# A change to a kernel

A Trainium2 kernel in raw Bass. Each change is traced through the code before it is run; then its result is given, and at the end why.

## The inputs

From the reference program:

~~~python
D_MODEL = 1024
BATCH = 1
SEQ = 256
DEPTH = 1
MIX_WIDTH = D_MODEL
MLA_WIDTH = MIX_WIDTH // 2
RET_WIDTH = MIX_WIDTH - MLA_WIDTH
MLA_HEADS = 4
MLA_NOPE_DIM = 128
MLA_ROPE_DIM = 64
MLA_QK_DIM = MLA_NOPE_DIM + MLA_ROPE_DIM
MLA_V_DIM = MLA_WIDTH // MLA_HEADS
MLA_Q_RANK = 256
MLA_KV_RANK = 128
Q_BLOCK = 128
RET_HEADS = 4
RET_HEAD_DIM = RET_WIDTH // RET_HEADS
RET_CHUNK = 128
MEM_TOKENS = 256
CROSS_HEADS = 4
CROSS_HEAD_DIM = D_MODEL // CROSS_HEADS
N_GROUPS = 4
EXPERTS_PER_GROUP = 8
N_EXPERTS = N_GROUPS * EXPERTS_PER_GROUP
TOP_K = 2
EXPERT_FF = 256
ROPE_BASE = 10000.0
EPS = 1e-6
NEG_INF = -1e30
IN_SPLITS = (MLA_Q_RANK, MLA_KV_RANK, MLA_ROPE_DIM, RET_WIDTH, RET_WIDTH, RET_WIDTH, RET_WIDTH)
IN_COLS = sum(IN_SPLITS)
D_RNN = D_MODEL
RG_HEADS = 4
RG_BLOCK = D_RNN // RG_HEADS
RG_C = 8.0
CONV4_WIDTH = 4
D_CONV = D_MODEL
CONV3_WIDTH = 3
D_FF = ((8 * D_MODEL + 3 * 256 - 1) // (3 * 256)) * 256
PLE_DIM = 256
W_IN = sum(IN_SPLITS_2)
def setup_inputs(seed=0):
    out = dict(first_inputs(seed))
    for name, value in second_inputs(seed + 1).items():
        if name != "x":
            out[name + "_2"] = value
    return out
def setup_inputs(seed=0):
    import zlib
    import numpy as np
    out = dict(_drawn_inputs(seed))
    spreads = {}
    factors = {'mla_q_norm_g': 7.698,
     'mla_kv_norm_g': 8.0,
     'mla_q_qk_g': 8.0,
     'mla_k_qk_g': 8.0,
     'ret_gn_g': 12.741,
     'cross_norm_g': 8.0,
     'mem_norm_g': 4.609,
     'cross_q_qk_g': 4.7,
     'cross_k_qk_g': 5.085,
     'b_rg_r_2': 200.0,
     'b_rg_i_2': 200.0,
     'g_ple_2': 200.0,
     'moe_norm_g': 8.0,
     'router_b_group': 8.0,
     'router_b_expert': 8.0,
     'g_mix_2': 8.0,
     'conv4_b_2': 64.0,
     'w_rg_r_2': 64.0,
     'w_rg_i_2': 38.0,
     'lru_lambda_2': 50.064,
     'g_ffn_2': 47.667,
     'p_2': 8.0,
     'conv4_w_2': 8.0,
     'w_ple_gate_2': 8.0,
     'w_ple_2': 8.0}
    for name, (base, spread) in spreads.items():
        noise = np.random.default_rng([zlib.crc32(name.encode()), seed]).standard_normal(out[name].shape)
        drawn = base * np.exp(spread * noise) if base else spread * noise
        out[name] = __import__('jax').numpy.asarray(drawn.astype(out[name].dtype))
    for name, factor in factors.items():
        out[name] = (out[name] * factor).astype(out[name].dtype)
    return out
~~~

## The kernel

This version passes the check below. Parts that the changes do not touch are left out, as marked.

~~~python
from contextlib import ExitStack
import numpy as np
import concourse.bass as bass
from concourse import mybir
F32 = mybir.dt.float32
F32R = mybir.dt.float32r
I32 = mybir.dt.int32
ALU = mybir.AluOpType
ACT = mybir.ActivationFunctionType
AX = mybir.AxisListType.X
P = 128
D = 1024
T = 2
KD = D // P
EPS = 1e-6
SLOT = 2048
RING = 3
# ... lines 18 to 20 left out
GROUPS, PER_GROUP = 4, 8
EXPERTS = GROUPS * PER_GROUP
FF = 256
D_FF = 2816
STEPS_FFN = D_FF // FF
STRIP = 32
QUAD = P // STRIP
QUADS = EXPERTS // QUAD
QUAD_UNITS = 3 * QUAD
# ... lines 30 to 35 left out
def constants():
    ident = np.eye(P, dtype=np.float32)
# ... lines 38 to 48 left out
    first = np.broadcast_to(np.arange(PER_GROUP, 0, -1), (P, PER_GROUP))
# ... lines 50 to 66 left out
def program(nc, a, out, ctx):
    def sb(name, shape, dt=F32):
        return ctx.enter_context(nc.sbuf_tensor(name, shape, dt))
    sems = {}
    def sem(name):
        if name not in sems:
            sems[name] = ctx.enter_context(nc.semaphore(name))
        return sems[name]
    bank = [ctx.enter_context(nc.psum_tensor(f"bank{b}", [P, 512], F32)) for b in range(8)]
# ... lines 76 to 79 left out
    stage = sb("stage", [P, RING, SLOT])
    split_memory, (w_hi, w_lo) = parts(("w_hi", [P, RING, SLOT], F32R), ("w_lo", [P, RING, SLOT], F32R))
# ... lines 82 to 84 left out
    zeros, ones, before_it = (sb(n, [P, P], F32R) for n in ("zeros", "ones", "before_it"))
    xs = sb("xs", [P, T, D])
# ... lines 87 to 94 left out
    slot_of = sb("slot_of", [P, T, P])
# ... lines 96 to 101 left out
    ident = const[:, 0:P]
# ... lines 103 to 109 left out
    norm_g = sb("norm_g", [P, 7, KD])
    ret_g = sb("ret_g", [P, HEADS])
    MEM_G, ATTN_G, CROSS_G, MOE_G, MIX_G, FFN_G, PLE_G, RET_G = range(8)
    def gain_of(gain, k):
        return ret_g[:, k - HEADS:k - HEADS + 1] if gain == RET_G else norm_g[:, gain, k:k + 1]
    gather_g = sb("gather_g", [P, KD])
# ... lines 116 to 146 left out
    hidden = sb("hidden", [P, T, FF])
# ... lines 148 to 159 left out
        at = taken[0]
# ... lines 161 to 189 left out
    q_crossT = turned[:, 0:2048].rearrange("p (j t) -> p j t", j=KD)
    c_scores = share1.rearrange("p (t h m) -> p t h m", t=T, h=HEADS)
# ... lines 192 to 197 stand in the diff
    xpad = rb("xpad", [P, 2, 259])
# ... lines 199 to 207 left out
    recurrent_memory.close()
# ... lines 209 to 215 stand in the diff
    chosen = eb("chosen", [P, T * EXPERTS], F32R)
    hot_rank = eb("hot_rank", [P, T, EXPERTS])
    counts = eb("counts", [P, EXPERTS])
    token_gates = eb("token_gates", [P, T, EXPERTS, 2])
    slot_gates = eb("slot_gates", [P, QUADS, 2])
    left_gates = eb("left_gates", [P, T, EXPERTS])
    x_sums, gate_scale = eb("x_sums", [P, T, 2]), eb("gate_scale", [P, T])
    over_n, over_i = eb("over_n", [P, 2]), eb("over_i", [P, 2], I32)
    eb("unused2", [P, 198])
# ... lines 225 to 231 stand in the diff
        return w.rearrange("(k p) n -> p k n", k=KD)[:, 4 * h:4 * h + 4, c0:c0 + n], 4 * n
    w_in, w_kv = a["w_in"][0], a["cross_w_kv"][0]
    before = []
# ... lines 235 to 246 left out
    U_OUT = len(before)
    U_CQ, U_CO = U_OUT + 4, U_OUT + 8
# ... lines 249 to 251 left out
    U_MOE = len(before)
    U_HEADS = U_MOE
    HEAD_GROUPS = (0, 1, 3, 4, None, 2, None, 5, 6)
    RX, GELU, C_CONV, X_CONV, RG_R, B_CONV, RG_I, G_R, G_C = range(9)
    UNITS_HEAD = len(HEAD_GROUPS)
    U_OUT2 = U_HEADS + UNITS_HEAD * HEADS
    U_FFN = U_OUT2 + 4
    FFN_BASE = U_FFN
    U_GATE = FFN_BASE + 3 * STEPS_FFN
    U_END = U_GATE + 4
# ... lines 262 to 276 left out
    class Stream:
# ... lines 278 to 287 left out
        def landings(self, u, per, i, pairs_only=False):
            n = 16 * self.uses(u, pairs_only)
            return i * (16 * self.uses(u + per, pairs_only) - n) + n if per and u + per < len(self.places) else n
        def last_in_slot(self, u):
            return max((v for v in range(u) if self.places[v] == self.places[u]), default=None)
    main = Stream([u % RING for u in range(U_END)], swiglu_pairs(FFN_BASE, STEPS_FFN))
    hi_ready, lo_ready, unit_done = main.hi_ready, main.lo_ready, main.unit_done
# ... lines 295 to 297 left out
    def load_unit(sp, src, cols, u0, st=main):
        slot_free(sp, st, u0)
        s = st.places[u0]
        dst = st.slot(u0)[:, 0:cols]
        if len(src.shape) == 3:
            dst = dst.rearrange("p (k n) -> p k n", k=src.shape[1])
        sp.dma_start(dst, src).then_inc(st.landed[s], 16)
    def load_both(sp, gate, up, u0, st=main):
# ... lines 306 to 308 left out
        for dst, src, landed in ((st.slot(u0)[:, 0:half], gate, st.landed), (st.slot(u0)[:, half:SLOT], up, st.up_landed)):
# ... lines 310 to 318 left out
    def chunk_of(v, c):
        return v.rearrange("p (k n) -> p k n", k=2)[:, :, 512 * c:512 * c + 512]
    def split_hi(act, cols, u0, per=0, i=0, st=main):
        s, src = u0 % RING, st.slot(u0)
        act.wait_ge(st.landed[st.places[u0]], st.landings(u0, per, i))
        if u0 >= RING:
            act.wait_ge(st.unit_done, count(u0 - RING + 1, per, i))
        if u0 in st.pairs:
            nc.scalar.activation(beside(w_hi, s, 0), of_both(st, u0, 0), ACT.Copy).then_inc(st.half_ready, 1)
            act.wait_ge(st.up_landed[st.places[u0]], st.landings(u0, per, i, pairs_only=True))
            nc.scalar.activation(beside(w_hi, s, 1), of_both(st, u0, 1), ACT.Copy).then_inc(st.hi_ready, 1)
            return
        half = cols // 2
        nc.scalar.activation(w_hi[:, s, 0:half], src[:, 0:half], ACT.Copy).then_inc(st.half_ready, 1)
        nc.scalar.activation(w_hi[:, s, half:cols], src[:, half:cols], ACT.Copy).then_inc(st.hi_ready, 1)
    def split_lo(dve, cols, u0, per=0, i=0, st=main):
        s, src = u0 % RING, st.slot(u0)
        half = cols // 2
        if u0 in st.pairs:
            dve.wait_ge(st.half_ready, count(u0 + 1, per, i))
            nc.vector.tensor_tensor(beside(w_lo, s, 0), of_both(st, u0, 0), beside(w_hi, s, 0).bitcast(F32), ALU.subtract)
            dve.wait_ge(st.hi_ready, count(u0 + 1, per, i))
            nc.vector.tensor_tensor(beside(w_lo, s, 1), of_both(st, u0, 1), beside(w_hi, s, 1).bitcast(F32),
                                    ALU.subtract).then_inc(st.lo_ready, 1)
            return
        dve.wait_ge(st.half_ready, count(u0 + 1, per, i))
        nc.vector.tensor_tensor(w_lo[:, s, 0:half], src[:, 0:half], w_hi[:, s, 0:half].bitcast(F32), ALU.subtract)
        dve.wait_ge(st.hi_ready, count(u0 + 1, per, i))
        nc.vector.tensor_tensor(w_lo[:, s, half:cols], src[:, half:cols], w_hi[:, s, half:cols].bitcast(F32),
                                ALU.subtract).then_inc(st.lo_ready, 1)
    def half_hi(act, u0, n, st=main):
        s, half = u0 % RING, cols_of(u0) // 2
        if n == 0:
            act.wait_ge(st.landed[st.places[u0]], st.landings(u0, 0, 0))
            act.wait_ge(st.unit_done, u0 - RING + 1)
        at = slice(half * n, half * n + half)
        nc.scalar.activation(w_hi[:, s, at], st.slot(u0)[:, at], ACT.Copy).then_inc(st.hi_ready if n else st.half_ready, 1)
# ... lines 356 to 358 left out
    def half_lo(dve, u0, n, st=main):
        s, half = u0 % RING, cols_of(u0) // 2
        at = slice(half * n, half * n + half)
        dve.wait_ge(st.hi_ready if n else st.half_ready, u0 + 1)
        ins = nc.vector.tensor_tensor(w_lo[:, s, at], st.slot(u0)[:, at], w_hi[:, s, at].bitcast(F32), ALU.subtract)
        if n:
            ins.then_inc(st.lo_ready, 1)
# ... lines 366 to 369 left out
    quarter_signal = (sem("quarter_hi"), main.half_ready, sem("quarter_hi"), main.hi_ready)
    def quarter_hi(u0, q):
        at = quarter(u0, q)
        nc.scalar.activation(w_hi[at], stage[at], ACT.Copy).then_inc(quarter_signal[q], 1)
    def quarter_hi_ready(eng, u0, q):
        eng.wait_ge(quarter_signal[q], (2 * u0 + 1, u0 + 1, 2 * u0 + 2, u0 + 1)[q])
    def quarter_lo(dve, u0, q):
        at = quarter(u0, q)
        quarter_hi_ready(dve, u0, q)
        nc.vector.tensor_tensor(w_lo[at], stage[at], w_hi[at].bitcast(F32), ALU.subtract)\
# ... lines 380 to 387 stand in the diff
        return i % QUAD_UNITS // QUAD
# ... lines 389 to 396 stand in the diff
    def unit_read(eng, i):
        eng.wait_ge(sem(UNITS_DONE[kind_of(i)]), (2 if kind_of(i) == 2 else 1) * QUAD * (i // QUAD_UNITS + 1))
# ... lines 399 to 411 left out
    where, b = {}, 7
    for name in products:
        name, b = name if isinstance(name, tuple) else (name, 4 + (b + 1) % 4)
        where[name] = b, sum(at == b for at, _ in where.values())
# ... lines 416 to 422 left out
    def fills(ins, name):
        ins.then_inc(filled[where[name][0] - 4], 1)
    def product(eng, name):
        b, g = where[name]
        eng.wait_ge(filled[b - 4], g + 1)
        return bank[b]
    def frees(ins, name):
        ins.then_inc(freed[where[name][0] - 4], 1)
    def been_read(eng, name):
        b, g = where[name]
        eng.wait_ge(freed[b - 4], g + 1)
# ... lines 434 to 478 left out
    NORMS = ("mem", "attn", "crossq", "moe", "mix", "ffn", "ple", "final")
    ROW_SUMS = ("kc", "lat", "k", "q", "qc")
    ROW_ROOTS = ("kc", "lat", "k", "gn", "q", "qc")
    def nth(names, name):
        return names.index(name) + 1
# ... lines 484 to 488 left out
    def high_ready(eng, name, n):
        eng.wait_ge(sem("xT_hi"), 4 * TURNED.index(name) + nth(TURN_ORDER.get(name, range(4)), n))
    def at_k(name, k):
        return (k + 4) % KD if name in SHIFTED else k
    def copy_half(eng, name, j, dst, scale):
        b = product(eng, name)
        return nc.scalar.activation(dst, b[:, 256 * j:256 * j + 256], ACT.Copy, scale=scale)
# ... lines 496 to 501 stand in the diff
        eng.wait_ge(sem("over_known"), 1)
        return eng.value_load(over_i[0:1, 0:1], min_val=0, max_val=1)
    def routing(dve, then):
        tt, ts, stt = nc.vector.tensor_tensor, nc.vector.tensor_scalar, nc.vector.scalar_tensor_tensor
# ... lines 506 to 523 left out
        equal, hot1, weights, hot1_mine = (field(n) for n in range(4))
# ... lines 525 to 555 left out
        def differences():
# ... lines 557 to 559 left out
            tt(by_row(flat_of(diffs)), by_row(flat_of(logits)), across(best_logit), ALU.subtract).then_inc(sem("route_diffs"), 1)
        def number_slots():
            dve.wait_ge(sem("experts_chosen"), 1)
# ... lines 563 to 569 stand in the diff
                .then_inc(sem("slots_filled"), 1)
        def scale_gates():
            dve.wait_ge(sem("norm_half"), nth(NORMS, "moe"))
            then(tt(gate_scale[:], half_rstd[:], rstd[:], ALU.mult))
        def weigh():
# ... lines 575 to 586 left out
            then(tt(group_sum, group_sum, gate_scale[:], ALU.mult))
# ... lines 588 to 594 stand in the diff
        return choose, differences, number_slots, keep_counts, fill_slots, scale_gates, weigh, count_overflow
    END_FIRST, END_SECOND = slice(512, 768), slice(768, D)
    def store(eng, t, at):
        eng.dma_start(out[0].rearrange("(t p) d -> p t d", p=P)[:, t, at], embed[:, t, at]).then_inc(sem("stored"), 16)
    block = ctx.enter_context(nc.Block())
    @block.sync
    def _(sp):
        def memory(c):
            at = slice(512 * c, 512 * c + 512)
            sp.dma_start(xs[:, :, at], a["mem"][0].rearrange("(t p) d -> p t d", p=P)[:, :, at]).then_inc(sem(f"mem_loaded{c}"), 16)
        def first_unit(k, n, landed):
            sp.dma_start(stage[:, 0, 512 * k:512 * (k + n)].rearrange("p (k n) -> p k n", k=n), before[0][0][:, k:k + n])\
                .then_inc(landed, 16)
        def expert(w, k):
            return a[w][0].rearrange("e (p k) n -> e p (k n)", k=k)
# ... lines 610 to 616 stand in the diff
        first_unit(1, 1, main.up_landed[1])
        first_unit(2, 2, main.up_landed[0])
        load_unit(sp, *before[1], 1)
        load_unit(sp, *before[2], 2)
        sp.dma_start(x[:], a["x"][0].rearrange("(t p) d -> p t d", p=P)).then_inc(sem("x_loaded"), 16)
        for u in range(3, U_MOE):
            load_unit(sp, *before[u], u)
# ... lines 624 to 630 stand in the diff
                load_both(sp, *both_of(e, half), u0, st)
            def step(i):
# ... lines 633 to 635 left out
                load_unit(sp, down_of(i), 2048, base + n + 4, st=st)
            both(0, 0, base)
            both(0, 1, base + 1)
            for i in range(steps - 1):
# ... lines 640 to 685 stand in the diff
        down2 = a["w_down_2"][0].rearrange("(c p k) n -> c p (k n)", k=2, p=P)
        swiglu_loads(lambda c, half: [gu2[:, 4 * half:4 * half + 4, w, bass.ds(c * FF, FF)] for w in range(2)],
                     lambda c: down2[bass.ds(c, 1)].rearrange("c p n -> p (c n)"), FFN_BASE, STEPS_FFN)
        for n, unit in enumerate(last):
            load_unit(sp, *unit, U_GATE + n)
        for n, (t, at) in enumerate(((0, slice(0, 512)), (0, slice(512, D)), (1, slice(0, 512)), (1, END_SECOND))):
# ... lines 692 to 695 left out
    def _(pool):
        nc.gpsimd.memset(one_col[:], 1.0).then_inc(sem("ones_set"), 1)
        pool.wait_ge(sem("x_loaded"), 16)
        for dst, src in small_loads:
# ... lines 700 to 706 left out
        pool.dma_start(p_in[:], a["p_2"][0, 0].rearrange("(t p) n -> p t n", p=P)).then_inc(sem("last_loaded"), 16)
        pool.wait_ge(sem("x_rnn"), 2)
        pool.dma_start(fin_g[:], row(a["g_final_2"]).to_broadcast([P, D])).then_inc(sem("last_loaded"), 16)
    @block.scalar
    def _(act):
        for dst, src in first_loads:
# ... lines 713 to 723 left out
        def root(dst, src, inverse_ready, n=1):
# ... lines 725 to 731 left out
            nc.scalar.activation(junk[:, 0], src[:, 0], ACT.Square, accum_out=sums[:, 0:1]).then_inc(sem("norm_sums"), 1)
# ... lines 733 to 760 left out
        def copy_to(dst, name, rows=P, **kw):
# ... lines 762 to 842 left out
        def wide_copy(c, u, dst, name=None):
# ... lines 844 to 869 left out
        def keys_values(w, dst, chunks=range(2)):
# ... lines 871 to 966 left out
        root(head_rstd[:, 0:8], head_inv[:, 0:8], "row_inverse", nth(ROW_ROOTS, "qc")).then_inc(sem("row_rstd"), 1)
# ... lines 968 to 985 left out
        frees(copy_to(p_turned[:], "pT"), "pT")
        splits_to(U_CO + 4)
# ... lines 988 to 1000 stand in the diff
        act.wait_ge(sem("biased_ready"), 1)
# ... lines 1002 to 1007 stand in the diff
        def swiglu(name, base, steps, scale_of):
            def tanhs(e):
                act.wait_ge(unit_done, up_done(base, e))
                for t in range(T):
                    nc.scalar.activation(silu_t[:, t], columns_bank(e, t)[:, 0:FF], ACT.Tanh, scale=scale_of(t)).then_inc(sem(name + "_tanh"), 1)
            def high(e, to=aT_hi):
                act.wait_ge(sem(name + "_turned"), e + 1)
                nc.scalar.activation(flat3(to[:, 0:2]), bank[6][:, :], ACT.Copy).then_inc(sem(name + "_aT_hi"), 1)
# ... lines 1016 to 1030 left out
        def expert_quad(q):
            act.wait_ge(sem("slots_turned"), q + 1)
            nc.scalar.activation(token_now[:].rearrange("p t s -> p (t s)"), bank[7][:, 2 * P:4 * P], ACT.Copy).then_inc(sem("token_now"), 1)
            nc.scalar.activation(slot_gates[:, q], bank[7][:, 0:2], ACT.Copy).then_inc(sem("slot_gates"), 1)
            act.wait_ge(sem("slot_gates"), q + 1)
            act.wait_ge(sem("ups_done"), QUAD * (q + 1))
            nc.scalar.activation(silu_t[:, 0], bank[6][:, 0:FF], ACT.Tanh, scale=slot_gates[:, q, 1:2]).then_inc(sem("expert_tanh"), 1)
            act.wait_ge(sem("expert_turned"), q + 1)
            nc.scalar.activation(hiddenT[:].rearrange("p k s -> p (k s)"), bank[7][:, 0:2 * P], ACT.Copy).then_inc(sem("hidden_copied"), 1)
            for c in range(2):
                act.wait_ge(sem("downs_done"), QUAD * (2 * q + c + 1))
                nc.scalar.activation(y_hi[:, c], bank[4 + c][:, :], ACT.Copy).then_inc(sem("expert_y_hi"), 1)
        def embed_copies(t):
            for c in range(2):
                act.wait_ge(sem("embed_filled"), 2 * t + c + 1)
                nc.scalar.activation(embed[:, t, 512 * c:512 * c + 512], bank[EMBED_BANKS[c]][:, :], ACT.Copy).then_inc(sem("embed_copied"), 1)
        for q in range(QUADS):
            if q == QUADS - 1:
                over_flag = overflow(act)
            expert_quad(q)
# ... lines 1051 to 1062 stand in the diff
                for t in range(T):
                    nc.scalar.activation(silu_t[:, t], bank[4 + t][:, 0:FF], ACT.Tanh, scale=half_rstd[:, t:t + 1]).then_inc(sem("over_tanh"), 1)
# ... lines 1065 to 1077 stand in the diff
        mix_squares(1, 1).then_inc(sem("norm_sums"), 1)
        warm_up(ACT.Sqrt)
        roots("mix")
        act.wait_ge(sem("ups_done"), QUAD * QUADS)
        split_hi(act, SLOT, U_HEADS + C_CONV)
        with act.Fori(0, HEADS) as h:
            def unit(j):
                split_hi(act, 512 if j in (RG_R, RG_I) else SLOT, U_HEADS + j, UNITS_HEAD, h)
            def done(j):
                act.wait_ge(unit_done, h * UNITS_HEAD + (U_HEADS + j + 1))
            def blocks(b):
# ... lines 1089 to 1091 left out
            nc.scalar.activation(rx_hi[:], rx[:].rearrange("p f t -> p (f t)"), ACT.Copy).then_inc(sem("rx_hi"), 1)
# ... lines 1093 to 1097 left out
            nc.scalar.activation(c_in[:], bank[2][:, :], ACT.Copy).then_inc(sem("c_copied"), 1)
# ... lines 1099 to 1102 left out
            for f in range(2):
                nc.scalar.activation(r_tanh[:, f], blocks(bank[7])[:, f], ACT.Tanh, scale=0.5,
                                     bias=half_br[:, bass.ds(h * 2 + f, 1)]).then_inc(sem("r_tanh"), 1)
# ... lines 1106 to 1152 left out
            nc.scalar.activation(ple_gate[:, t, at], x[:, t, at], ACT.Square, accum_out=total).then_inc(sem("norm_sums"), 1)
# ... lines 1154 to 1166 left out
        act.wait_ge(sem("norm_sums"), len(NORMS) + 3)
# ... lines 1168 to 1173 left out
        nc.scalar.activation(last, last, ACT.Copy, scale=inverse[:, 1:2]).then_inc(sem("result_half"), 1)
# ... lines 1175 to 1177 left out
    def _(dve):
# ... lines 1179 to 1188 left out
        tt, ts, stt = nc.vector.tensor_tensor, nc.vector.tensor_scalar, nc.vector.scalar_tensor_tensor
# ... lines 1190 to 1220 left out
        def rope(src, dst, lo, hi, ta, tb, heads=HEADS):
# ... lines 1222 to 1490 left out
            tt(dst, dst, pair(C_CO + 1)[t][:, :], ALU.add).then_inc(sem("x_cross"), 1)
            dve.wait_ge(sem("x_cross"), 2 + t)
# ... lines 1493 to 1502 left out
        tt(sums[:], x_sums[:, :, 0], x_sums[:, :, 1], ALU.add).then_inc(sem("norm_sums"), 1)
# ... lines 1504 to 1553 left out
        def expert_quad(q):
# ... lines 1555 to 1558 left out
            stt(silu_g[:, 0], silu_t[:, 0], 1.0, bank[6][:, 0:FF], ALU.add, ALU.mult).then_inc(sem("expert_silu"), 1)
            dve.wait_ge(sem("expert_silu"), q + 1)
            stt(hidden[:, 0], bank[6][:, FF:2 * FF], slot_gates[:, q, 0:1], silu_g[:, 0], ALU.mult, ALU.mult).then_inc(sem("expert_hidden"), 1)
            if q < QUADS - 1:
                gather_scaled(q + 1)
            for c in range(2):
                dve.wait_ge(sem("expert_y_hi"), 2 * q + c + 1)
                tt(y_lo[:, c], bank[4 + c][:, :], y_hi[:, c].bitcast(F32), ALU.subtract).then_inc(sem("expert_y_lo"), 1)
        def add_returned(returned, signal):
            for n in range(4):
                dve.wait_ge(sem(returned), n + 1)
                dst = x[:, n % 2, 512 * (n // 2):512 * (n // 2) + 512]
                tt(dst, dst, bank[n][:, :], ALU.add).then_inc(sem(signal), 1)
        for q in range(QUADS):
# ... lines 1573 to 1585 stand in the diff
                    dve.wait_ge(sem("over_tanh"), e * 2 + (t + 1))
                    stt(silu_g[:, t], silu_t[:, t], 1.0, bank[4 + t][:, 0:FF], ALU.add, ALU.mult).then_inc(sem("over_silu"), 1)
                for t in range(T):
                    dve.wait_ge(sem("over_silu"), e * 2 + (t + 1))
                    stt(hidden[:, t], bank[4 + t][:, FF:2 * FF], left_gates[:, t, bass.ds(e, 1)], silu_g[:, t], ALU.mult, ALU.mult)\
# ... lines 1591 to 1598 stand in the diff
        inverse_of(inverse[:], sums[:], D, "norm_sums", nth(NORMS, "mix"), "norm_inverse")
        dve.wait_ge(sem("norm_rstd"), nth(NORMS, "mix"))
        nc.vector.tensor_copy(row_wide, rstd[:].unsqueeze(2).to_broadcast([P, T, P])).then_inc(sem("row_wide"), 1)
        halves("mix")
# ... lines 1603 to 1607 left out
        ins = tt(scale_row2, scale_row, scale_row, ALU.mult)
        frees(ins, "scales")
        been_read(dve, "scales")
        with dve.Fori(0, HEADS) as h:
# ... lines 1612 to 1618 left out
            def done(j):
                dve.wait_ge(unit_done, h * UNITS_HEAD + (U_HEADS + j + 1))
# ... lines 1621 to 1724 left out
            dve.wait_ge(sem("norm_sums"), len(NORMS) + 1)
# ... lines 1726 to 1737 left out
        end_squares(0, right, result_sums[:, 0, 1:2]).then_inc(sem("norm_sums"), 1)
# ... lines 1739 to 1741 left out
        for at in (left, right):
# ... lines 1743 to 1746 left out
        dve.wait_ge(sem("norm_sums"), len(NORMS) + 2)
# ... lines 1748 to 1750 left out
        end_squares(1, END_SECOND, end_sums[:, 1:2]).then_inc(sem("norm_sums"), 1)
# ... lines 1752 to 1759 left out
    def _(pe):
        mm = nc.tensor.matmul
# ... lines 1762 to 1773 left out
        def transpose(o, src):
            return nc.tensor.transpose(o, src, ident)
# ... lines 1776 to 1849 left out
        def turn(name, src, waits, pairs=range(4)):
            for s, n in waits:
                pe.wait_ge(sem(s), n)
            view = src[:].rearrange("p t (k q) -> p t k q", k=KD)
            for n in pairs:
                b = to_fill(pe, f"{name}{n}")
                for j in range(2):
                    for t in range(T):
                        ins = transpose(b[:, 256 * j + P * t:256 * j + P * t + P], view[:, t, 2 * n + j])
                fills(ins, f"{name}{n}")
# ... lines 1860 to 2112 left out
        def last_columns(t, before={}):
# ... lines 2114 to 2123 left out
        def turn_tile(t):
            pe.wait_ge(sem("x_cross"), 2 + t)
# ... lines 2126 to 2130 left out
        def route_tile(t, ks):
            if ks[0] == 0:
                to_fill(pe, f"router{t}")
            for k in ks:
                ins = mm(bank[where[f"router{t}"][0]][:, 0:CHOICES], raw_turned[:, k, P * t:P * t + P], r_w[:, k],
                         start=k == 0, stop=k == KD - 1)
            if ks[-1] == KD - 1:
                fills(ins, f"router{t}")
        early, late = range(0, KD // 2), range(KD // 2, KD)
        pe.wait_ge(lo_ready, U_CO + 4)
# ... lines 2141 to 2143 left out
        def first_products():
            been_read(pe, "moe0")
            been_read(pe, "moe1")
            for t in range(T):
                route_tile(t, early)
        last_columns(1, before={1: lambda: turn_tile(0), 3: first_products}).then_inc(unit_done, 1)
        def waiting(n):
# ... lines 2151 to 2175 stand in the diff
            units = [QUAD_UNITS * q + QUAD * kind + j for j in range(QUAD)]
            units_here(pe, q, kind)
            for k in range(KD):
                if kind == 0 and k % 4 == 0:
                    pe.wait_ge(sem("rows_ready"), 2 * q + k // 4 + 1)
                for j, i in enumerate(units):
                    ins = mm(bank[6][strip(j), FF * kind:FF * kind + FF], xg[:, k, strip(j)], expert_unit(i)[:, FF * k:FF * k + FF],
                             start=k == 0, stop=k == KD - 1)
                    if k == KD - 1:
                        ins.then_inc(sem(UNITS_DONE[kind]), 1)
# ... lines 2186 to 2192 stand in the diff
            for t in range(T):
                ins = transpose(bank[7][:, 2 * P + P * t:2 * P + P * t + P], slot_of[:, t])
# ... lines 2195 to 2201 left out
        def down(q):
            units = [QUAD_UNITS * q + QUAD * 2 + j for j in range(QUAD)]
            units_here(pe, q, 2)
# ... lines 2205 to 2210 stand in the diff
                        ins = mm(bank[4 + c][strip(j), :], hiddenT[:, k, strip(j)], expert_unit(i)[:, at:at + 512], start=k == 0, stop=k == 1)
                        if k == 1:
                            ins.then_inc(sem("downs_done"), 1)
        def bring_back(q):
            pe.wait_ge(sem("token_now"), q + 1)
            for c in range(2):
# ... lines 2217 to 2219 left out
                pe.wait_ge(sem("expert_y_lo"), 2 * q + c + 1)
                for t in range(T):
# ... lines 2222 to 2227 stand in the diff
            else:
                pe.wait_ge(sem("ple_loaded"), 16)
                been_read(pe, "pT")
# ... lines 2231 to 2236 left out
        for q in range(QUADS):
# ... lines 2238 to 2243 left out
            if q == QUADS - 1:
                pe.wait_ge(sem("embed_copied"), 4)
# ... lines 2246 to 2256 stand in the diff
            ins.then_inc(sem("over_started"), 1)
# ... lines 2258 to 2264 stand in the diff
                ins.then_inc(sem("over_columns"), 1)
                pe.wait_ge(sem("over_hidden"), e * 2 + 2)
                view = hidden[:].rearrange("p t (q k) -> p t k q", k=2)
# ... lines 2268 to 2270 left out
                ins.then_inc(sem("over_turned"), 1)
# ... lines 2272 to 2282 left out
        def swiglu(name, base, steps):
            def columns_of(half, u0, per, i, before={}):
                pe.wait_ge(lo_ready, count(u0 + 1, per, i))
# ... lines 2286 to 2329 left out
            def step(i, first=False, final=False):
# ... lines 2331 to 2338 left out
                else:
                    down(i - 1, base + 1, 3, i, first=first)
                    turn_hidden(i)
            step(1, first=True)
            with pe.Fori(2, steps - 1) as i:
# ... lines 2344 to 2351 stand in the diff
            for t in range(T):
                ins = transpose(b[:, P * t:P * t + P], row_wide[:, t])
# ... lines 2354 to 2364 stand in the diff
                            turn_scales()
# ... lines 2366 to 2383 left out
            def block_diagonal(j, b):
                pe.wait_ge(lo_ready, h * UNITS_HEAD + (U_HEADS + j + 1))
# ... lines 2386 to 2403 left out
        head(0, first=True)
# ... lines 2405 to 2413 left out
        def gate_tile(o, t, c, half, first=0):
# ... lines 2415 to 2454 left out
~~~

## The check

Each version is built for the chip and then run in the instruction-level simulator with its race detector on. The run must end, and the outputs must be finite and agree with the reference within bounds. A version can fail by a data race, a semaphore race, a deadlock, NaN or inf, wrong values, a read of memory that it has not written, or a refusal by the build. The simulator fills memory that was never written with NaN and refuses most reads of bytes that still belong to an earlier tile. The race detector takes semaphore waits and drains, with what follows from them, as order. Queue order serves between TensorE's matmuls and transposes, except in the row-tile case below; on another engine it does not order a compute instruction's write after an earlier compute instruction's read, whatever the distance. It also counts as data races, when nothing orders them, two engines on one PSUM bank and 32-partition quadrant, reads included; two matmuls from different row tiles of one tiling mode into one bank and quadrant; and two Pool instructions in which different Q7 cores both read or both write the same 16 partitions, the cores being counted from each operand's start partition. A wait on an engine's compute instruction covers its earlier compute instructions. Most reads of SBUF or PSUM bytes last written under another tensor's name are refused, padding included.

## Change 1, to the kernel above

~~~diff
--- before.py
+++ after.py
@@ -192,6 +192,7 @@
     c_probsT = share2.rearrange("p (t h m) -> p t h m", t=T, h=HEADS)
     qk_r = [xs[:, :, 256 * w:256 * w + 256].rearrange("p t (h d) -> p t h d", h=HEADS) for w in (0, 1)]
     attention_memory.close()
+    embed = sb("embed", [P, T, D])
     recurrent_memory = ExitStack()
     def rb(name, shape, dt=F32):
         return recurrent_memory.enter_context(nc.sbuf_tensor(name, shape, dt))
@@ -209,7 +210,7 @@
     expert_memory = ExitStack()
     def eb(name, shape, dt=F32):
         return expert_memory.enter_context(nc.sbuf_tensor(name, shape, dt))
-    over_keys, over_values, over_scores = (eb(n, [P, SLOT])[:] for n in ("over_keys", "over_values", "over_scores"))
+    over_values, over_scores = (eb(n, [P, SLOT])[:] for n in ("over_values", "over_scores"))
     raw_turned = eb("raw_turned", [P, KD, T * P])
     over_latent = [eb(f"over_latent{n}", [P, SLOT])[:] for n in range(2)]
     logits, biased, diffs, exps = (eb(n, [P, T, FIELDS * PER_GROUP]) for n in ("logits", "biased", "diffs", "exps"))
@@ -225,7 +226,10 @@
     over_queries, over_turned = (eb(n, [P, SLOT])[:] for n in ("over_queries", "over_turned"))
     over_hT = over_queries.rearrange("p (a k n) -> p a k n", a=4, k=2)[:, 0]
     expert_memory.close()
-    embed, p_in = xs, hidden
+    p_in = hidden
+    kept = xs[:].rearrange("p t (k q) -> p t k q", k=KD)
+    def by_part(c, t):
+        return kept[:, t, :, 64 * c:64 * c + 64].rearrange("p k q -> p q k")
     ple_gate = sb("ple_gate", [P, T, D])
     fin_g = sb("fin_g", [P, D])
     def columns(w, c0, n, h):
@@ -380,8 +384,10 @@
             .then_inc(main.lo_ready if q == 3 else sem("first_lo"), 1)
     HI, LO = [whole[:, s] for s in range(RING)], [whole[:, RING + s] for s in range(RING)]
     ROWS_UNIT = 7
-    places = [HI[0], LO[0], HI[1], LO[1], over_latent[0], over_latent[1], over_turned, over_keys, over_queries, over_scores,
-              xs[:].rearrange("p t n -> p (t n)"), stage[:, 2], stage[:, 0], stage[:, 1], over_values, HI[2], LO[2]]
+    def whole_of(v):
+        return v[:].rearrange("p t n -> p (t n)")
+    places = [over_latent[0], over_latent[1], over_turned, over_queries, over_scores, whole_of(embed), over_values,
+              stage[:, 2], stage[:, 0], stage[:, 1], whole_of(x), HI[2], LO[2], HI[0], LO[0], HI[1], LO[1], whole_of(raw_turned)]
     LAPS = len(places)
     units_landed = [[sem(f"{kind}_landed{n}") for n in range(2)] for kind in ("gates", "ups", "downs")]
     def kind_of(i):
@@ -389,8 +395,8 @@
     def expert_unit(i):
         return rows_unit[:] if i == ROWS_UNIT else places[(i - (i > ROWS_UNIT)) % LAPS]
     def before_in_place(i):
-        n = i - LAPS
-        return n - 1 if n <= ROWS_UNIT else n
+        n = i - (i > ROWS_UNIT) - LAPS
+        return n + (n >= ROWS_UNIT)
     def units_here(eng, q, kind):
         eng.wait_ge(units_landed[kind][q % 2], 16 * QUAD * (q // 2 + 1))
     UNITS_DONE = ("gates_done", "ups_done", "downs_done")
@@ -496,6 +502,8 @@
     def up_done(base, e):
         return base + 2 if isinstance(e, int) and e == 0 else e * 3 + (base + 1)
     EMBED_BANKS = (4, 5)
+    def of_columns(v, f):
+        return v.rearrange("p (k n) -> p k n", k=KD)[:, :, P * f:P * f + P]
     def by_slots(v):
         return v.rearrange("p t (e s) -> p t e s", e=QUAD)
     def overflow(eng):
@@ -563,7 +571,8 @@
             b = product(dve, "rank")
             then(stt(flat_of(hot_rank), b[:, 0:T * EXPERTS], 1.0, chosen[:].bitcast(F32), ALU.add, ALU.mult))
         def keep_counts():
-            frees(nc.vector.tensor_copy(counts[:], bank[where["rank"][0]][:, T * EXPERTS:(T + 1) * EXPERTS]), "rank")
+            dve.wait_ge(sem("experts_counted"), 1)
+            nc.vector.tensor_copy(counts[:], bank[3][:, 0:EXPERTS]).then_inc(sem("counts_kept"), 1)
         def fill_slots(q):
             tt(by_slots(slot_of[:]), slot_numbers[:, 1:STRIP + 1].unsqueeze(1).unsqueeze(1).to_broadcast([P, T, QUAD, STRIP]),
                hot_rank[:, :, QUAD * q:QUAD * q + QUAD].unsqueeze(3).to_broadcast([P, T, QUAD, STRIP]), ALU.is_equal)\
@@ -588,7 +597,7 @@
             nc.vector.tensor_copy(token_gates[:, :, :, 1], half_rstd[:].unsqueeze(2).to_broadcast([P, T, EXPERTS])).then_inc(sem("token_gates"), 1)
             tt(token_gates[:, :, :, 0], chosen_exps, by_token(group_sum).to_broadcast([P, T, EXPERTS]), ALU.mult).then_inc(sem("token_gates"), 1)
         def count_overflow():
-            been_read(dve, "rank")
+            dve.wait_ge(sem("counts_kept"), 1)
             then(ts(counts[:], counts[:], STRIP + 0.5, None, ALU.is_gt))
             then(nc.vector.tensor_reduce(over_n[:, 0:1], counts[:], AX, ALU.max))
             nc.vector.tensor_copy(over_i[:, 0:1], over_n[:, 0:1]).then_inc(sem("over_known"), 1)
@@ -610,7 +619,13 @@
         experts_w = expert("expert_w_gate", KD), expert("expert_w_up", KD), expert("expert_w_down", 2)
         def load_expert(sp, i):
             q, kind = i // QUAD_UNITS, kind_of(i)
-            sp.dma_start(expert_unit(i), experts_w[kind][QUAD * q + i % QUAD]).then_inc(units_landed[kind][q % 2], 16)
+            src = experts_w[kind][QUAD * q + i % QUAD]
+            sp.dma_start(expert_unit(i), src).then_inc(units_landed[kind][q % 2], 16)
+        def load_last_downs(c, landed):
+            for i in range(QUADS * QUAD_UNITS - QUAD, QUADS * QUAD_UNITS):
+                unit_read(sp, before_in_place(i))
+                src = experts_w[2][i % QUAD + EXPERTS - QUAD]
+                sp.dma_start(chunk_of(expert_unit(i), c), chunk_of(src, c)).then_inc(landed, 16)
         memory(0)
         first_unit(0, 1, main.landed[0])
         memory(1)
@@ -624,7 +639,7 @@
             if u == U_CO:
                 sp.wait_ge(sem("x_attn"), 1)
                 sp.dma_start(ple_w[:], a["w_ple_2"][0].rearrange("(p k) n -> p (k n)", k=2)).then_inc(sem("ple_loaded"), 16)
-                for i in (4, 5, 6):
+                for i in (0, 1, 2):
                     load_expert(sp, i)
         def swiglu_loads(both_of, down_of, base, steps, st=main):
             def both(e, half, u0):
@@ -640,46 +655,54 @@
                 step(i)
             load_unit(sp, down_of(steps - 1), 2048, base + 3 * steps - 1, st=st)
         sp.wait_ge(lo_ready, U_CO + 2)
-        load_expert(sp, 12)
+        load_expert(sp, 8)
         sp.wait_ge(sem("cross_scored"), 4)
-        load_expert(sp, 8)
-        load_expert(sp, 9)
+        load_expert(sp, 3)
+        load_expert(sp, 5)
         been_read(sp, "cp11")
-        load_expert(sp, 10)
-        product(sp, "catc1")
-        load_expert(sp, 11)
+        load_expert(sp, 4)
         product(sp, "catc3")
-        load_expert(sp, 15)
-        for u, units in ((U_CO + 2, (13,)), (U_CO + 3, (14,))):
+        load_expert(sp, 6)
+        for u, i in ((U_CO + 2, 9), (U_CO + 3, 10)):
             sp.wait_ge(lo_ready, u + 1)
-            for i in units:
-                load_expert(sp, i)
-        for u, units in ((U_CO + 1, (16, 17)), (U_CO + 2, (0, 1)), (U_CO + 3, (2, 3, ROWS_UNIT))):
+            load_expert(sp, i)
+        for u, units in ((U_CO + 1, (12, 13)), (U_CO + 2, (14, 15)), (U_CO + 3, (ROWS_UNIT, 16, 17))):
             sp.wait_ge(unit_done, u + 1)
             for i in units:
                 load_expert(sp, i)
-        for i in range(LAPS + 1, QUADS * QUAD_UNITS):
+        for t in range(T):
+            product(sp, f"router{t}")
+        load_expert(sp, 18)
+        sp.wait_ge(sem("norm_sums"), nth(NORMS, "moe"))
+        sp.wait_ge(sem("x_kept"), 4)
+        load_expert(sp, 11)
+        for i in range(LAPS + 1, QUADS * QUAD_UNITS - QUAD):
             unit_read(sp, before_in_place(i))
             load_expert(sp, i)
-        with sp.If(overflow(sp) > 0):
+        load_last_downs(0, units_landed[2][1])
+        load_last_downs(1, sem("last_halves"))
+        w_in2 = a["w_in_2"][0].rearrange("(k p) n -> p k n", k=KD)
+        rg = [a[w][0].rearrange("h (k p) n -> h p k n", k=2) for w in ("w_rg_r_2", "w_rg_i_2")]
+        def load_head(h, j):
+            u, group = U_HEADS + UNITS_HEAD * h + j, HEAD_GROUPS[j]
+            if group is None:
+                load_unit(sp, rg[j != RG_R][h:h + 1].rearrange("h p k n -> p (h k) n"), 512, u)
+            else:
+                load_unit(sp, w_in2[:, :, bass.ds(h * 256 + group * D, 256)], 2048, u)
+        over_flag = overflow(sp)
+        sp.wait_ge(sem("downs_done"), 2 * QUAD * (QUADS - 1))
+        for j in range(RING):
+            load_head(0, j)
+        with sp.If(over_flag > 0):
             sp.wait_ge(sem("over_started"), 1)
-            blocks = [a[w][0].rearrange("e (k p) n -> e p k n", k=KD) for w in ("expert_w_gate", "expert_w_up")]
             with sp.Fori(0, EXPERTS) as e:
                 sp.wait_ge(sem("over_started"), e + 1)
-                for dst, src in zip((over_keys, over_values), blocks):
-                    sp.dma_start(dst[:].rearrange("p (k n) -> p k n", k=KD), src[bass.ds(e, 1)].rearrange("e p k n -> p (e k) n"))\
-                        .then_inc(sem("over_landed"), 16)
-                sp.dma_start(over_scores[:], experts_w[2][bass.ds(e, 1)].rearrange("e p n -> p (e n)")).then_inc(sem("over_landed"), 16)
-        sp.wait_ge(sem("downs_done"), 2 * QUAD * (QUADS - 1))
-        w_in2 = a["w_in_2"][0].rearrange("(k p) n -> p k n", k=KD)
-        rg = [a[w][0].rearrange("h (k p) n -> h p k n", k=2) for w in ("w_rg_r_2", "w_rg_i_2")]
+                for dst, src in zip((over_latent[0], over_latent[1], over_scores), experts_w):
+                    sp.dma_start(dst, src[bass.ds(e, 1)].rearrange("e p n -> p (e n)")).then_inc(sem("over_landed"), 16)
         for h in range(HEADS):
-            for j, group in enumerate(HEAD_GROUPS):
-                u = U_HEADS + UNITS_HEAD * h + j
-                if group is None:
-                    load_unit(sp, rg[j != RG_R][h:h + 1].rearrange("h p k n -> p (h k) n"), 512, u)
-                else:
-                    load_unit(sp, w_in2[:, :, bass.ds(h * 256 + group * D, 256)], 2048, u)
+            for j in range(UNITS_HEAD):
+                if h or j >= RING:
+                    load_head(h, j)
         for n, unit in enumerate(middle):
             load_unit(sp, *unit, U_OUT2 + n)
         gu2 = a["w_gate_up_2"][0].rearrange("(k p) (w n) -> p k w n", k=KD, w=2)
@@ -988,13 +1011,18 @@
         warm_up(ACT.Sqrt)
         def turned_high(n, to, cols):
             return nc.scalar.activation(to, product(act, f"moe{n}")[:, 0:cols].rearrange("p (k q) -> p k q", k=to.shape[1]), ACT.Copy)
+        def keep(c, t):
+            nc.scalar.activation(by_part(c, t), x[:, t, 512 * c:512 * c + 512].rearrange("p (q k) -> p q k", k=KD), ACT.Copy).then_inc(sem("x_kept"), 1)
         act.wait_ge(sem("x_cross"), 1)
+        keep(0, 0)
         for n in range(2):
             frees(turned_high(n, raw_turned[:, 2 * n:2 * n + 2], 512), f"moe{n}")
+        frees(turned_high(2, raw_turned[:, KD // 2:, 0:P], 512), "moe2")
         for t in range(T):
             ins = nc.scalar.activation((silu_t, silu_g)[t][:].rearrange("p t f -> p (t f)"), x[:, t, 0:512], ACT.Square, accum_out=x_sums[:, t, 0:1])
         ins.then_inc(sem("first_squares"), 1)
-        frees(turned_high(2, raw_turned[:, KD // 2:, 0:P], 512), "moe2")
+        keep(0, 1)
+        keep(1, 0)
         for n in (3, 4):
             frees(turned_high(n, raw_turned[:, 2 * n - 2:2 * n, P:2 * P], 256), f"moe{n}")
         roots("moe")
@@ -1002,6 +1030,8 @@
         for t in range(T):
             frees(nc.scalar.activation(logits[:, t, 0:CHOICES], product(act, f"router{t}")[:, 0:CHOICES], ACT.Copy, scale=rstd[:, t:t + 1]),
                   f"router{t}")
+        act.wait_ge(sem("x_cross"), 3)
+        keep(1, 1)
         warm_up(ACT.Exp)
         act.wait_ge(sem("route_diffs"), 1)
         nc.scalar.activation(exps[:], diffs[:], ACT.Exp).then_inc(sem("route_exps"), 1)
@@ -1051,12 +1081,16 @@
             if q == QUADS - 2:
                 for t in range(T):
                     embed_copies(t)
-        def first_head_splits():
-            act.wait_ge(sem("gates_done"), QUAD * QUADS)
-            for u in (U_HEADS, U_HEADS + 1):
-                split_hi(act, SLOT, u)
-        with act.If(over_flag < 1):
-            first_head_splits()
+        def first_columns_hi(f):
+            u, s = U_HEADS, U_HEADS % RING
+            if f == 0:
+                act.wait_ge(main.landed[s], main.landings(u, 0, 0))
+                act.wait_ge(sem("gates_done"), QUAD * QUADS)
+            nc.scalar.activation(of_columns(w_hi[:, s], f), of_columns(stage[:, s], f), ACT.Copy).then_inc(hi_ready if f else main.half_ready, 1)
+        first_columns_hi(0)
+        for c in range(2):
+            act.wait_ge(sem("expert_returned"), 2 * c + 1)
+            nc.scalar.activation(x[:, 0, 512 * c:512 * c + 512], bank[2 * c][:, :], ACT.Copy).then_inc(sem("x_moe0"), 1)
         with act.If(over_flag > 0):
             with act.Fori(0, EXPERTS) as e:
                 act.wait_ge(sem("over_columns"), e + 1)
@@ -1065,13 +1099,14 @@
                 act.wait_ge(sem("over_turned"), e + 1)
                 nc.scalar.activation(over_hT.rearrange("p k n -> p (k n)"), bank[6][:, :], ACT.Copy).then_inc(sem("over_copied"), 1)
             act.wait_ge(sem("x_over"), 4)
-            first_head_splits()
         def mix_squares(c, t):
             at = slice(512 * c, 512 * c + 512)
-            act.wait_ge(sem("x_moe"), 2 * c + t + 1)
+            act.wait_ge(sem("x_moe1" if t else "x_moe0"), c + 1)
             unread = (y_tanh, gr_tanh, gc_tanh, states)[2 * c + t]
             return nc.scalar.activation(unread[:], x[:, t, at], ACT.Square, accum_out=result_sums[:, t, c:c + 1])
         high_parts("mix", MIX_G)
+        first_columns_hi(1)
+        split_hi(act, SLOT, U_HEADS + 1)
         mix_squares(0, 0)
         mix_squares(0, 1)
         mix_squares(1, 0)
@@ -1573,13 +1608,25 @@
             if q == QUADS - 1:
                 over_flag = overflow(dve)
             expert_quad(q)
-        add_returned("expert_returned", "x_moe")
-        with dve.If(over_flag < 1):
-            split_lo(dve, SLOT, U_HEADS)
+        def first_columns_lo(f):
+            s = U_HEADS % RING
+            dve.wait_ge(hi_ready if f else main.half_ready, U_HEADS + 1)
+            tt(of_columns(w_lo[:, s], f), of_columns(stage[:, s], f), of_columns(w_hi[:, s], f).bitcast(F32), ALU.subtract)\
+                .then_inc(lo_ready if f else sem("first_columns"), 1)
+        def copy_sum(c):
+            dve.wait_ge(sem("expert_returned"), 2 * c + 2)
+            nc.vector.tensor_copy(x[:, 1, 512 * c:512 * c + 512], bank[2 * c + 1][:, :]).then_inc(sem("x_moe1"), 1)
+        copy_sum(0)
+        first_columns_lo(0)
+        copy_sum(1)
         with dve.If(over_flag > 0):
-            dve.wait_ge(sem("x_moe"), 4)
+            for name in ("x_moe0", "x_moe1"):
+                dve.wait_ge(sem(name), 2)
             stt(left_gates[:], hot_rank[:], STRIP + 0.5, token_gates[:, :, :, 0], ALU.is_gt, ALU.mult)
-            tt(raw_turned[:], raw_turned[:], norm_g[:, MOE_G].unsqueeze(2).to_broadcast([P, KD, T * P]), ALU.mult).then_inc(sem("over_rows"), 1)
+            dve.wait_ge(sem("over_blocks"), KD)
+            for k in range(KD):
+                ins = ts(raw_turned[:, k], bank[4 + k // 2][:, 256 * (k % 2):256 * (k % 2) + 256], gather_g[:, k:k + 1], None, ALU.mult)
+            ins.then_inc(sem("over_rows"), 1)
             dve.wait_ge(sem("over_rows"), 1)
             with dve.Fori(0, EXPERTS) as e:
                 for t in range(T):
@@ -1591,8 +1638,8 @@
                         .then_inc(sem("over_hidden"), 1)
             add_returned("over_returned", "x_over")
             dve.wait_ge(sem("x_over"), 4)
-            split_lo(dve, SLOT, U_HEADS)
         low_parts("mix", MIX_G)
+        first_columns_lo(1)
         split_lo(dve, SLOT, U_HEADS + 1)
         dve.wait_ge(sem("norm_sums"), nth(NORMS, "mix"))
         then(tt(sums[:], result_sums[:, :, 0], result_sums[:, :, 1], ALU.add))
@@ -2151,25 +2198,26 @@
             for _ in range(n):
                 mm(bank[3][:, 0:P], zeros[:], ones[:], start=True, stop=True)
         been_read(pe, "moe2")
+        route_tile(0, late)
         turn_tile(1)
-        route_tile(0, late)
         been_read(pe, "moe3")
         been_read(pe, "moe4")
         route_tile(1, late)
-        waiting(16)
+        waiting(24)
         pe.wait_ge(sem("experts_chosen"), 1)
         b = to_fill(pe, "rank")
         mm(b[:, 0:T * EXPERTS], before_it[:], chosen[:], start=True, stop=False)
-        mm(b[:, EXPERTS:T * EXPERTS], ones[:], chosen[:, 0:EXPERTS], start=False, stop=True)
+        fills(mm(b[:, EXPERTS:T * EXPERTS], ones[:], chosen[:, 0:EXPERTS], start=False, stop=True), "rank")
         for t in range(T):
-            ins = mm(b[:, T * EXPERTS:(T + 1) * EXPERTS], ones[:], chosen[:, EXPERTS * t:EXPERTS * t + EXPERTS], start=t == 0, stop=t == T - 1)
-        fills(ins, "rank")
-        x_blocks = x[:].rearrange("p t (q k) -> p t k q", k=KD)
+            ins = mm(bank[3][:, 0:EXPERTS], ones[:], chosen[:, EXPERTS * t:EXPERTS * t + EXPERTS], start=t == 0, stop=t == T - 1)
+        ins.then_inc(sem("experts_counted"), 1)
         def gather(q):
+            if q == 0:
+                pe.wait_ge(sem("x_kept"), 4)
             pe.wait_ge(sem("slots_filled"), q + 1)
             for k in range(KD):
                 for t in range(T):
-                    ins = mm(bank[4 + k // 4][:, P * (k % 4):P * (k % 4) + P], x_blocks[:, t, k], slot_of[:, t], start=t == 0, stop=t == T - 1)
+                    ins = mm(bank[4 + k // 4][:, P * (k % 4):P * (k % 4) + P], kept[:, t, k], slot_of[:, t], start=t == 0, stop=t == T - 1)
                 if k % 4 == 3:
                     ins.then_inc(sem("expert_gathered"), 1)
         def columns(q, kind):
@@ -2186,7 +2234,7 @@
         def turn_slots(q):
             if q == 0:
                 pe.wait_ge(sem("token_gates"), 2)
-                been_read(pe, "rank")
+                pe.wait_ge(sem("counts_kept"), 1)
             for j in range(QUAD):
                 for t in range(T):
                     mm(bank[7][strip(j), 0:2], slot_of[:, t, strip(j)], token_gates[:, t, QUAD * q + j], start=t == 0, stop=t == T - 1)
@@ -2205,6 +2253,8 @@
             pe.wait_ge(sem("hidden_copied"), q + 1)
             pe.wait_ge(sem("rows_ready"), 2 * min(q + 2, QUADS))
             for c in range(2):
+                if q == QUADS - 1 and c:
+                    pe.wait_ge(sem("last_halves"), 16 * QUAD)
                 for k in range(2):
                     at = D * k + 512 * c
                     for j, i in enumerate(units):
@@ -2222,6 +2272,10 @@
                     ins = mm(bank[2 * c + t][:, :], token_now[:, t], y_lo[:, c], start=False, stop=q == QUADS - 1)
                     if q == QUADS - 1:
                         ins.then_inc(sem("expert_returned"), 1)
+        def add_tokens():
+            for c in range(2):
+                for t in range(T):
+                    mm(bank[2 * c + t][:, :], ident, by_part(c, t), start=False, stop=False)
         def embed_products(t):
             if t:
                 pe.wait_ge(sem("embed_copied"), 2)
@@ -2246,11 +2300,18 @@
                 over_flag = overflow(pe)
             down(q)
             bring_back(q)
+            if q == QUADS - 3:
+                add_tokens()
             if q == QUADS - 2:
                 for t in range(T):
                     embed_products(t)
         def overflow_experts():
-            pe.wait_ge(sem("x_moe"), 4)
+            for name in ("x_moe0", "x_moe1"):
+                pe.wait_ge(sem(name), 2)
+            for k in range(KD):
+                for t in range(T):
+                    ins = transpose(bank[4 + k // 2][:, 256 * (k % 2) + P * t:256 * (k % 2) + P * t + P], kept[:, t, k])
+                ins.then_inc(sem("over_blocks"), 1)
             pe.wait_ge(sem("over_rows"), 1)
             for n in range(4):
                 ins = mm(bank[n][:, :], zeros[:], y_hi[:, 0], start=True, stop=False)
@@ -2258,7 +2319,7 @@
             with pe.Fori(0, EXPERTS) as e:
                 pe.wait_ge(sem("over_landed"), e * 48 + 48)
                 for t in range(T):
-                    for at, weights in ((0, over_keys), (FF, over_values)):
+                    for at, weights in ((0, over_latent[0]), (FF, over_latent[1])):
                         for k in range(KD):
                             ins = mm(bank[4 + t][:, at:at + FF], raw_turned[:, k, P * t:P * t + P], weights[:, FF * k:FF * k + FF],
                                      start=k == 0, stop=k == KD - 1)
@@ -2344,8 +2405,8 @@
                 step(i)
             step(steps - 1, final=True)
             down(steps - 1, base + 3 * steps - 1, 0, 0, last_step=True)
-        turn("mix", x, [("x_moe", 2)], (0, 1))
-        turn("mix", x, [("x_moe", 4)], (2, 3))
+        turn("mix", x, [("x_moe0", 1), ("x_moe1", 1)], (0, 1))
+        turn("mix", x, [("x_moe0", 2), ("x_moe1", 2)], (2, 3))
         def turn_scales():
             pe.wait_ge(sem("row_wide"), 1)
             b = to_fill(pe, "scales")
@@ -2354,11 +2415,14 @@
             fills(ins, "scales")
         def head(h, first=False):
             def features(j, b):
-                pe.wait_ge(lo_ready, h * UNITS_HEAD + (U_HEADS + j + 1))
+                if not (first and j == RX):
+                    pe.wait_ge(lo_ready, h * UNITS_HEAD + (U_HEADS + j + 1))
                 s = (U_HEADS + j) % RING
                 for f in range(2):
                     if first and j == RX and f == 0:
+                        pe.wait_ge(sem("first_columns"), 1)
                         highs_first(s, b)
+                        pe.wait_ge(lo_ready, U_HEADS + 1)
                         continue
                     for k in range(KD):
                         if first and j == GELU and f == 0 and k == 6:
~~~

### Trace

1. Hunks in order.
- `embed` becomes an `sb` of [P, T, D] (8192 B per partition) before the recurrent stack.
- `over_keys` (8192 B) leaves the expert stack.
- `kept` views `xs`, and `by_part` is added.
- `places` is reordered to 18 entries and now includes `embed`, `x` and `raw_turned`. `before_in_place` is rewritten.
- `of_columns` is added.
- `keep_counts` reads bank 3 and signals `counts_kept`. `count_overflow` waits on that.
- SP: new load order, half loads for the last downs (`last_halves`), and three head units issued before the overflow `If`.
- ACT: four `keep` copies (`x_kept`), `moe2` freed earlier, `first_columns_hi`, and `x_moe0`.
- DVE: `first_columns_lo`, `copy_sum` (`x_moe1`), and overflow rows read from banks 4 to 7.
- PE: router order, `rank` filled by its second product, counts into bank 3, gather from `kept`, `add_tokens`, `last_halves`, overflow transposes, new `x_moe*` waits, and `first_columns`.

2. Space and aliases. `embed` takes the bytes `over_keys` had, so the expert tensors keep their addresses. Recurrent tensors move up by 8192 B. Their sizes are left out, so no total can be formed. Unit 5 goes to `embed` after `cross_scored` 4, the wait that guarded `over_keys`. Units 3, 4 and 6 have the waits the queries, scores and values buffers had.

3. Do the place numbers agree? Units 0 to 6 use places 0 to 6, and unit 7 is `rows_unit`. Units 8, 9 and 10 use stage 2, 0 and 1. Unit 11 uses `x`, units 12 to 17 the HI/LO pairs, and unit 18 `raw_turned`. Unit 19 gives n = 0 and waits for unit 0. Unit 26 gives n = 7 and waits for unit 8, and 25 % 18 = 7 matches. Unit 91 gives n = 72, unit 73, and both map to place 0. Units 92 to 95 use places 1 to 4 and follow units 74 to 77. This closes.

4. Can a landing count be met by a later quad? Unit 32 shares a semaphore with units 8 to 11. Before it, SP has issued unit 29, whose `unit_read` is of unit 11 and asks for `downs_done` 8. So quad 0 has finished its downs. Quad 7 needs 256 on `units_landed[2][1]`: 64 each from quads 1, 3 and 5, and 64 from chunk 0. Chunk 1 has its own 64 on `last_halves`. `chunk_of` takes 512 columns at 1024k + 512c, as `down` reads them.

5. Is `x` free for unit 11? PE's transposes of `x` precede the last product of `router1`, and SP waits for both router products. `norm_sums` covers the DVE squares, and `x_kept` 4 covers ACT. `keep(1, 0)` reads columns 512 and up of tile 0 with no wait of its own. It follows the product of `moe2`, made by `turn_tile(0)` after `x_cross` 2. `keep(1, 1)` waits for `x_cross` 3. The last unit in `x` is 83, a quad 6 down, read before `expert_returned`.

6. Values of `kept`. Source element 8q + k goes to `kept[:, t, k, q]`, the same selection as the removed `x_blocks`. `add_tokens` streams (q, k), giving 64·8 = 512 outputs in natural column order. It accumulates with `start=False` after quad 5, before the final quad, so banks 0 to 3 hold `x` plus the expert sum. Returned counts 1 and 3 are banks 0 and 2 for ACT; 2 and 4 are banks 1 and 3 for DVE. These agree.

7. Early head loads. SP waits for `downs_done` 56, and stage slots last held units 80 to 82, all quad 6 downs. The first two head units' HI/LO held quad 7 gates, for which ACT waits 32 on `gates_done`. DVE follows through `half_ready`, and PE through `first_columns`. The body of `highs_first` is left out.

8. Bank 3. `waiting` and the counts are both PE, in order. DVE reads after `experts_counted`, and PE waits for `counts_kept` in `turn_slots(0)`, before `bring_back(0)`. That wait also covers the earlier DVE read of `rank`, so the data is safe.

9. What happened to the release of `rank`? The removed line was `frees(nc.vector.tensor_copy(counts[:], ...), "rank")`, which added 1 to `freed[where["rank"][0] - 4]`. Its replacement does `.then_inc(sem("counts_kept"), 1)` only. `number_slots` is printed whole: a wait, `b = product(dve, "rank")`, and `then(stt(...))`, with no `frees`. Both `been_read(..., "rank")` waits were replaced, so they do not hang. PE still calls `to_fill(pe, "rank")`, so `rank` still has its place in `where`, with its index g in one of banks 4 to 7.

10. Does a later name need that count? `where` gives each later name in the bank an index that includes `rank`. `been_read` waits for `g + 1` on `freed`. If `rank` has index g, the next name has g + 1, and its own release brings the semaphore only to g + 1 where its `been_read` asks for g + 2. After the experts, `turn("mix", x, ...)` calls `to_fill` for `mix0` to `mix3`. Without explicit banks in the list, the rule `4 + (b + 1) % 4` spreads these four over all of banks 4 to 7. `scales` follows with `been_read(dve, "scales")`. The product list and the body of `to_fill` are left out, but the latter's purpose is to hold a refill until earlier names have been released.

11. Could another increment make it up? The added ACT and DVE instructions signal `x_kept`, `x_moe0`, `x_moe1`, `first_columns` and `counts_kept`, none of them a `freed` semaphore. The `frees` of `moe2` only moves. The `freed` count of the `rank` bank stays one short on every schedule.

12. The overflow branch. PE transposes eight blocks into banks 4 to 7, and DVE waits for `over_blocks` 8 before reading. `raw_turned` last held unit 90, a quad 7 up. This closes and does not repair the missing count.

13. Weighing. The placement, gather and token-sum changes close. The lost release of `rank` is certain. PE is expected to stop when it refills that bank for `mix`, with ACT, DVE and SP then waiting on PE. The remaining doubt is the unprinted product list and `to_fill`. The forecast is a deadlock.

Verdict before the run: it deadlocks (chance of passing: 7 in 100).

### Result

The version deadlocked.

~~~text
DeadlockException: Deadlock detected!
simulate(): machine quiescent with 22 timeline(s) still parked — deadlock:
  core 0 I-1202: parked on SemWait { wait: SyncWait { sync_type: semaphore, id: 120, ant_name: Some("bank7_filled"), wait_mode: sem_ge_imm, wait_value: Some(18), wait_reg: None }, receive_overhead_ns: 8 }
  core 0 I-2356: parked on SemWait { wait: SyncWait { sync_type: semaphore, id: 151, ant_name: Some("xT_hi"), wait_mode: sem_ge_imm, wait_value: Some(24), wait_reg: None }, receive_overhead_ns: 7 }
  core 0 I-354: parked on SemWait { wait: SyncWait { sync_type: semaphore, id: 107, ant_name: Some("w_lo_ready"), wait_mode: sem_ge_imm, wait_value: Some(33), wait_reg: None }, receive_overhead_ns: 0 }
[cut]
~~~

## Trying a fix

Steps 9 to 11 found this fault. The cut message shows the wait for `bank7_filled` 18, likely ACT awaiting a `mix` product; `xT_hi` 24 and `w_lo_ready` 33 likely follow from it. The counts copy must release `rank` again, since it follows `number_slots` on DVE.

~~~diff
--- before.py
+++ after.py
@@ -573,5 +573,5 @@
         def keep_counts():
             dve.wait_ge(sem("experts_counted"), 1)
-            nc.vector.tensor_copy(counts[:], bank[3][:, 0:EXPERTS]).then_inc(sem("counts_kept"), 1)
+            frees(nc.vector.tensor_copy(counts[:], bank[3][:, 0:EXPERTS]), "rank")
         def fill_slots(q):
             tt(by_slots(slot_of[:]), slot_numbers[:, 1:STRIP + 1].unsqueeze(1).unsqueeze(1).to_broadcast([P, T, QUAD, STRIP]),
@@ -598,5 +598,5 @@
             tt(token_gates[:, :, :, 0], chosen_exps, by_token(group_sum).to_broadcast([P, T, EXPERTS]), ALU.mult).then_inc(sem("token_gates"), 1)
         def count_overflow():
-            dve.wait_ge(sem("counts_kept"), 1)
+            been_read(dve, "rank")
             then(ts(counts[:], counts[:], STRIP + 0.5, None, ALU.is_gt))
             then(nc.vector.tensor_reduce(over_n[:, 0:1], counts[:], AX, ALU.max))
@@ -2235,5 +2235,5 @@
             if q == 0:
                 pe.wait_ge(sem("token_gates"), 2)
-                pe.wait_ge(sem("counts_kept"), 1)
+                been_read(pe, "rank")
             for j in range(QUAD):
                 for t in range(T):
~~~

One increment per name returns to the `freed` semaphore, so the refill for `mix` should be granted. The release sits on the copy out of bank 3, after the `rank` read in DVE order, so both `been_read` waits cover the rank data and the counts. No space is added. The deadlock ended the run before the later head code, so an alias or race there could still show; the traced counts of `x_moe0` and `x_moe1` make a pass likely. Chance of passing: 86 in 100.

The patched version passed the check.

The run confirms that the returned count ends the deadlock and that no second fault shows in the check; the patched version was not run on a chip. The patch cures the fault. The counts stay in bank 3, and only the private semaphore is given up. "must release `rank` again" is too strong: a later DVE instruction could carry the release too. The order of the copy after `number_slots` rests on left-out call lines. No hunk was tested alone.

## Why change 1 failed

The rule comes from the code: `freed` is one counted semaphore per bank, and `been_read` waits for `g + 1` on it, with g counted over all names placed in that bank, so a name keeps its share of the count even when nothing waits on it directly. Before the change, `frees(..., "rank")` on the counts copy supplied that share. A chip would hang too (not run); the Trainium skill's page on debugging hangs names an unsatisfiable set of semaphore waits as a usual cause.

The trace in hindsight. Steps 9 to 11 decided it: the lost release, the later `g + 1` waits, and no other increment. The list in step 11 leaves out signals of the added ACT and DVE instructions: `half_ready`, `hi_ready`, `lo_ready` and, in the overflow branch, `over_rows`. None of these is a `freed` semaphore either, so its conclusion stands. Step 10 rested on the unprinted product list and the body of `to_fill`; the passing run supports it, since the patch changes only that release and its waits. Step 7 left `highs_first` open and step 2 the recurrent space. The patched version passed with those lines unchanged, which settles both for the check.

To carry over. When a change replaces a release on a counted, shared semaphore with a private one, check whether later users of the same bank still count that release, even if every wait on the released name was replaced too.
